# A change to a kernel

A Trainium2 kernel in raw Bass. Each change is traced through the code before it is run; then its result is given, and at the end why.

## The inputs

From the reference program:

~~~python
D_MODEL = 1024
BATCH = 1
SEQ = 1024
DEPTH = 1
CHUNK = 64
N_MIXERS = 2
D_FF = 2816
N_Q_HEADS = 16
N_KV_HEADS = 4
HEAD_DIM = 64
GQA_GROUP = N_Q_HEADS // N_KV_HEADS
Q_DIM = N_Q_HEADS * HEAD_DIM
KV_DIM = N_KV_HEADS * HEAD_DIM
QKV_DIM = Q_DIM + 2 * KV_DIM
WINDOW = 128
WINDOW_CHUNKS = WINDOW // CHUNK
N_PREV_CHUNKS = WINDOW_CHUNKS - 1
KEY_SPAN = WINDOW_CHUNKS * CHUNK
EXPAND = 2
D_INNER = EXPAND * D_MODEL
SSM_HEAD_DIM = 64
SSM_HEADS = D_INNER // SSM_HEAD_DIM
SSM_GROUPS = 8
HEADS_PER_GROUP = SSM_HEADS // SSM_GROUPS
D_STATE = 128
CONV_WIDTH = 4
CONV_DIM = D_INNER + 2 * SSM_GROUPS * D_STATE
IN_PROJ_DIM = D_INNER + CONV_DIM + SSM_HEADS
DT_MIN = 0.001
DT_MAX = 0.1
NORM_EPS = 1e-6
kernel_name = "hybrid_swa_sink_mamba2_macaron"
_drawn_inputs = setup_inputs
def setup_inputs(seed: int = 0) -> dict:
    key = jax.random.key(seed)
    ks = iter(jax.random.split(key, 40))
    n_attn = (DEPTH + N_MIXERS - 1) // N_MIXERS
    n_ssm = (DEPTH + N_MIXERS - 2) // N_MIXERS
    f32 = jnp.float32
    def nrm(shape, fan_in):
        return jax.random.normal(next(ks), shape, f32) * fan_in ** -0.5
    def gain(shape):
        return 1.0 + 0.02 * jax.random.normal(next(ks), shape, f32)
    def small(shape, s=0.01):
        return s * jax.random.normal(next(ks), shape, f32)
    x = jax.random.normal(next(ks), (BATCH, SEQ, D_MODEL), f32)
    u = jax.random.uniform(next(ks), (n_ssm, SSM_HEADS), f32)
    dt0 = jnp.exp(u * (math.log(DT_MAX) - math.log(DT_MIN)) + math.log(DT_MIN))
    dt_bias = dt0 + jnp.log(-jnp.expm1(-dt0))
    a_log = jnp.log(jax.random.uniform(next(ks), (n_ssm, SSM_HEADS), f32, 1.0, 16.0))
    return {
        "x": x,
        "ffn1_norm": gain((DEPTH, D_MODEL)),
        "ffn1_w_gate": nrm((DEPTH, D_MODEL, D_FF), D_MODEL),
        "ffn1_w_up": nrm((DEPTH, D_MODEL, D_FF), D_MODEL),
        "ffn1_w_down": nrm((DEPTH, D_FF, D_MODEL), D_FF),
        "mix_norm": gain((DEPTH, D_MODEL)),
        "ffn2_norm": gain((DEPTH, D_MODEL)),
        "ffn2_w_gate": nrm((DEPTH, D_MODEL, D_FF), D_MODEL),
        "ffn2_w_up": nrm((DEPTH, D_MODEL, D_FF), D_MODEL),
        "ffn2_w_down": nrm((DEPTH, D_FF, D_MODEL), D_FF),
        "attn_w_qkv": nrm((n_attn, D_MODEL, QKV_DIM), D_MODEL),
        "attn_b_qkv": small((n_attn, QKV_DIM)),
        "attn_sinks": small((n_attn, N_Q_HEADS), 0.5),
        "attn_w_o": nrm((n_attn, Q_DIM, D_MODEL), Q_DIM),
        "attn_b_o": small((n_attn, D_MODEL)),
        "ssm_w_in": nrm((n_ssm, D_MODEL, IN_PROJ_DIM), D_MODEL),
        "ssm_conv_w": nrm((n_ssm, CONV_WIDTH, CONV_DIM), CONV_WIDTH),
        "ssm_conv_b": small((n_ssm, CONV_DIM)),
        "ssm_dt_bias": dt_bias,
        "ssm_a_log": a_log,
        "ssm_d": gain((n_ssm, SSM_HEADS)),
        "ssm_norm": gain((n_ssm, D_INNER)),
        "ssm_w_out": nrm((n_ssm, D_INNER, D_MODEL), D_INNER),
        "final_norm": gain((D_MODEL,)),
    }
def setup_inputs(seed=0):
    import zlib
    import numpy as np
    out = dict(_drawn_inputs(seed))
    spreads = {}
    factors = {'ffn1_norm': 6.908,
     'mix_norm': 8.0,
     'ffn2_norm': 21.663,
     'attn_b_qkv': 5.3,
     'attn_sinks': 8.0,
     'attn_b_o': 46.32,
     'final_norm': 8.441}
    for name, (base, spread) in spreads.items():
        noise = np.random.default_rng([zlib.crc32(name.encode()), seed]).standard_normal(out[name].shape)
        drawn = base * np.exp(spread * noise) if base else spread * noise
        out[name] = __import__('jax').numpy.asarray(drawn.astype(out[name].dtype))
    for name, factor in factors.items():
        out[name] = (out[name] * factor).astype(out[name].dtype)
    return out
~~~

## The kernel

This version passes the check below. Parts that the changes do not touch are left out, as marked.

~~~python
from contextlib import ExitStack
import concourse.bass as bass
from concourse import mybir
P = 128
T, D, F = 1024, 1024, 2816
TT, KD = T // P, D // P
HALF = 512
GROUP = 2 * P
GROUPS = F // GROUP
HEADS, KV_HEADS, DH, CHUNK = 16, 4, 64, 64
KV_DIM = KV_HEADS * DH
EPS = 1e-6
RING = 4
# ... lines 14 to 17 left out
A11, A12, S2, S3, S1, A22, S4, A21 = range(8)
PRODUCTS = 7
# ... lines 20 to 37 left out
N_FFN1, N_MIX, N_FFN2, N_FINAL = 0, TT, 2 * TT, 3 * TT
N_FFN = [N_FFN1, N_FFN2]
QKV_TILES = [("v", 0, 0), ("v", 1, 0)] + [t for i in range(2)
                                          for t in [("k", i, 0)] + [("q", i, e) for e in range(4)]]
# ... lines 42 to 49 stand in the diff
    return (0, 5) if group < 4 else (4, 5)
def qkv_done(n):
    half, j = divmod(n, 12)
# ... lines 53 to 73 stand in the diff
def trunk(nc, x, ffn1_norm, ffn1_w_gate, ffn1_w_up, ffn1_w_down, mix_norm, ffn2_norm,
          ffn2_w_gate, ffn2_w_up, ffn2_w_down, w_qkv, b_qkv, sinks, w_o, b_o, final_norm, out):
    ctx = ExitStack()
    base = -(-nc.sbuf_base // 64) * 64
    def at(name, kb, shape, dt=F32, skip=0):
        return nc.alloc_sbuf_tensor_at(name, shape, dt, offset=base + kb * KB + skip)
    x_res = at("x_res", 0, [P, TT, D])
    hT = at("hT", 32, [P, 2, 2, KD, HALF], F32R)
    w = at("w", 96, [P, 6, 2, KD * P], F32R)
# ... lines 83 to 89 left out
    hn = at("hn", 192, [P, 4, D])
# ... lines 91 to 93 left out
    norm_w = at("norm_w", 208, [P, D])
    q_T = {key: at(f"q_T{key[0]}{key[1]}", 96 + 8 * slot, [P, HALF // CHUNK, 4, CHUNK])
           for key, slot in Q_SLOT.items()}
    forms = at("forms", 32, [P, PRODUCTS, 2, 4, HALF], F32R)
    stage = [at("stage_g", 144, [P, KD, GROUP]), at("stage_u", 152, [P, KD, GROUP])]
    early = [[168, 172], [176, 180], [160, 164]]
    low, high = [[0, 4], [8, 12]], [[16, 20], [24, 28]]
    slot_kb = [early + low + high, early + high + low]
    slot = [[[at(f"slot{q}{k}{m}", slot_kb[q][k][m], [P, 2, 4, P], F32R) for m in range(2)]
# ... lines 103 to 109 stand in the diff
    buf = [at(f"buf{b}", 192 + 2 * b, [P, HALF]) for b in range(7)]
    down_w = [at(f"down_w{r}", kb, [P, GROUPS, HALF]) for r, kb in enumerate((32, 96, 118, 152))]
    B11, B21, B12, B22 = range(4)
    a_ring = [at(f"a_ring{r}", 64 + 4 * r if r < 4 else 158 + 4 * r, [P, 2, HALF], F32R) for r in range(SPLITS)]
    a_raw = [at(f"a_raw{r}", (64 + 4 * r if r < 4 else 158 + 4 * r) + 2, [P, HALF]) for r in range(SPLITS)]
    b_ring = [at(f"b_ring{r}", 80 + 4 * r if r < 4 else 166 + 4 * r, [P, 2, HALF], F32R) for r in range(SPLITS)]
    junk_mix = at("junk_mix", 140, [P, D])
    ident = at("ident", 212, [P, P])
    v_bias = at("v_bias", 212, [P, KV_DIM], skip=512)
# ... lines 119 to 131 left out
    with ctx:
        def sem(name):
            return ctx.enter_context(nc.semaphore(name))
        def bank(name):
            return ctx.enter_context(nc.psum_tensor(name, [P, HALF], F32))
        banks = [bank(f"bank{n}") for n in range(8)]
        x_loaded = [sem(f"x_loaded{t}") for t in range(TT)]
        spilled = [sem(f"spilled{t}") for t in range(TT)]
# ... lines 140 to 171 left out
        square_done = sem("square_done")
        var_done = sem("var_done")
# ... lines 174 to 181 stand in the diff
        turned = sem("turned")
        hT_hi_done = sem("hT_hi_done")
# ... lines 184 to 199 left out
        pv_done = sem("pv_done")
# ... lines 201 to 206 left out
        def nth(i, per, start):
            return i * per + start
# ... lines 209 to 214 stand in the diff
                engine.wait_ge(down_full, 28 * q + 4 * p + 4)
            else:
# ... lines 217 to 219 left out
        def _(sp):
            def row_of(vector):
                return vector.rearrange("(o n) -> o n", o=1).broadcast_to([P, D])
            def load_norm(vector, norms_before):
                if norms_before:
                    sp.wait_ge(hn_done, norms_before)
# ... lines 226 to 231 left out
            def load_x(source, t):
                sp.dma_start(x_res[:, t, :], source[t * P:(t + 1) * P, :]).then_inc(x_loaded[t], 16)
            def spill_x(t):
                sp.wait_ge(ring_free, RING + (R_O + O_UNITS if t < 4 else R_O + 2 * O_UNITS - 2 * (TT - 1 - t)))
                sp.dma_start(x_mid[t * P:(t + 1) * P, :], x_res[:, t, :]).then_inc(spilled[t], 16)
            def load_down_w(q, r, c):
                two, dh = [(0, 0), (1, 0), (0, 1), (1, 1)][r]
                g = slice(4 * c, min(4 * c + 4, GROUPS))
                rows = downs[q].rearrange("(g two p) n -> two p g n", two=2, p=P)
# ... lines 241 to 385 left out
            for n in range(TT - 1):
                t = tile_of(N_FINAL + n)
                sp.wait_ge(hn_done, N_FINAL + n + 1)
                sp.dma_start(out[t * P:(t + 1) * P, :], hn[:, n % 4, :]).then_inc(stored[n % 4], 16)
            t = tile_of(N_FINAL + TT - 1)
            for dh in range(2):
                sp.wait_ge(last_finished, dh + 1)
                cols = slice(dh * HALF, (dh + 1) * HALF)
                sp.dma_start(out[t * P:(t + 1) * P, cols], hn[:, (TT - 1) % 4, cols]).then_inc(stored[(TT - 1) % 4], 16)
            for s in range(4):
                sp.wait_ge(stored[s], 16 * (TT // 4 + (1 if s == (TT - 1) % 4 else 0)))
        @block.gpsimd
        def _(pool):
            pool.memset(ident[:, :], 0.0).then_inc(ident_ready, 1)
# ... lines 400 to 429 stand in the diff
                pool.wait_ge(hn_done, N_MIX + t + 1)
                pool.tensor_tensor(x_res[:, t, :], x_res[:, t, :], b_o_row[:, :], ALU.add).then_inc(b_o_added, 1)
            pool.memset(v_at[0:64, 0, :], 0.0).then_inc(v_zeroed, 1)
            for b in range(32):
# ... lines 434 to 436 left out
                    pool.wait_ge(probs_zeroed, b + 1 if b < 8 else b - 5)
# ... lines 438 to 445 stand in the diff
                mm = None
                for n, ((w_hi, w_lo), (m_hi, m_lo)) in enumerate(parts):
                    for v, (lhs, rhs) in enumerate(((w_hi, m_hi), (w_hi, m_lo), (w_lo, m_hi))):
                        mm = pe.matmul(psum, lhs, rhs, start=(first and n == 0 and v == 0),
                                       stop=(last and n == len(parts) - 1 and v == 2),
                                       skip_group_check=True)
                return mm
            def columns(slot_, half, ks):
# ... lines 454 to 492 stand in the diff
                    pe.wait_ge(hidden_done, 4 * GROUPS * q + (1 if p == 4 else 2))
                three_passes(banks[m if p in (0, 1, 4, 5) else 2 + m][:, :],
                             [((slot[q][b][m][:, 0, kt, :], slot[q][b][m][:, 1, kt, :]),
                               (forms[:, FORM_AT[form], 0, kt, :], forms[:, FORM_AT[form], 1, kt, :]))
                              for kt in range(4)], p % 2 == 0, p % 2 == 1).then_inc(gate_up_done, 1)
            def gate_up_step(q, i, g0, k, m, first=False):
                others = others_before(q, g0)
# ... lines 500 to 506 stand in the diff
                    pe.wait_ge(hidden_done, 4 * GROUPS * q + (3 if k == 0 else 4))
                elif k == 0:
                    pe.wait_ge(hidden_done if m else silu_done, nth(i, 4, 4 * (GROUPS * q + g0)))
                elif k == 1:
                    pe.wait_ge(block_summed, nth(i, 6, 6 * others - 1 + m))
                elif k in (2, 4, 6):
                    pe.wait_ge(part_copied, nth(i, 6, 6 * others + k - 1 + m))
                elif k in (3, 5):
                    pe.wait_ge(block_summed, nth(i, 6, 6 * others + k - 2 + m))
                three_passes(banks[y_bank if k in (1, 3, 5) else x_bank][:, :],
                             [((slot[q][k][m][:, 0, kt, :], slot[q][k][m][:, 1, kt, :]),
                               (forms[:, k, 0, kt, :], forms[:, k, 1, kt, :])) for kt in range(4)],
                             k in (0, 1, 3), k in (1, 5, 6)).then_inc(gate_up_done, 1)
            def group(q, i, g0):
# ... lines 521 to 553 stand in the diff
            def down_tile(q, n, j):
                p, g = divmod(n, GROUPS)
                r = n % SPLITS
                rows = slice(j * P, (j + 1) * P)
                if g == 0 and p >= 2:
                    pe.wait_ge(down_free, 28 * q + 4 * (p - 2) + j + 1)
                mm = three_passes(banks[4 * (1 - p % 2) + j][:, :],
                                  [((a_ring[r][:, 0, rows], a_ring[r][:, 1, rows]),
                                    (b_ring[r][:, 0, :], b_ring[r][:, 1, :]))],
                                  g == 0 and p in (0, 1, 3), g == GROUPS - 1 and p in (1, 5, 6))
                if g == GROUPS - 1:
                    mm.then_inc(down_full, 1)
                elif j == 3 and (n < LAST_STEPS or not q):
                    mm.then_inc(down_step, 1)
# ... lines 568 to 589 left out
            def turn(t):
                if t == 0:
                    pe.wait_ge(down_free, 24)
                elif t >= 2:
                    pe.wait_ge(hT_ready, t - 1)
                pe.wait_ge(hn_done, N_MIX + t + 1)
                for k in range(KD):
                    mm = pe.transpose(banks[2 * (t % 2) + k // 4][:, (k % 4) * P:(k % 4 + 1) * P],
# ... lines 598 to 604 stand in the diff
                if j == 0:
# ... lines 606 to 609 left out
                three_passes(banks[4 + r % RING][:, 0:KV_DIM],
# ... lines 611 to 613 left out
            def qk_unit(half, j, part=None):
# ... lines 615 to 619 left out
                mm = three_passes(banks[4 + r % RING][:, :], columns(QKV_SLOT[j % 3], half, ks),
                                  part != 1, part != 0)
                if part != 0:
                    mm.then_inc(ring_full, 1)
            def o_unit(half, n):
                g, rest = divmod(n, 8)
                j, dh = divmod(rest, 2)
                rows = slice(j * P, (j + 1) * P)
# ... lines 628 to 637 left out
            def scores(u):
# ... lines 639 to 642 left out
                for s in range(2):
                    rows = slice(64 * s, 64 * s + 64)
                    for cc in range(2):
                        c = 2 * (4 * half + j) + cc
                        for pair in range(2):
                            lhs = q_T[half, i][rows, 2 * j + cc, 2 * pair:2 * pair + 2, :].rearrange("p e q -> p (e q)")
                            col = (2 * cc + pair) * P
                            if c == 0:
                                for n in range(2):
                                    mm = pe.matmul(banks[s][:, col + 64 * n:col + 64 * n + 64], lhs,
                                                   k_T[rows, i, 0:64], start=True, stop=True)
                            else:
                                mm = pe.matmul(banks[s][:, col:col + P], lhs,
                                               k_T[rows, i, 64 * (c - 1):64 * (c + 1)], start=True, stop=True)
                    mm.then_inc(scores_done, 1)
            def turn_probs(u):
                for s in range(2):
# ... lines 660 to 665 left out
                    for block_ in range(4):
                        mm = pe.transpose(banks[2 + s][:, block_ * P:(block_ + 1) * P], probs[:, b % 4, block_, :], ident[:, :])
                    mm.then_inc(probs_turned, 1)
            def times_v(u):
                pe.wait_ge(v_split_done, u + 1)
                for s in range(2):
                    pe.wait_ge(probs_T_ready, 2 * u + s + 1)
                    for cc in range(2):
                        cols = slice(cc * 256, (cc + 1) * 256)
                        mm = three_passes(banks[2 + s][:, cols],
# ... lines 676 to 685 left out
            pe.wait_ge(hT_ready, TT)
# ... lines 687 to 714 left out
            times_v(15)
# ... lines 716 to 723 stand in the diff
            def hi_of(stage_, slot_view):
                act.activation(slot_view, stage_, ACT.Copy).then_inc(proj_hi, 1)
            def square_to(m, dst):
# ... lines 727 to 730 left out
                act.activation(dst, x_res[:, tile_of(m), :], ACT.Square,
                               accum_out=stat[:, SS, m % 4:m % 4 + 1]).then_inc(square_done, 1)
            def root(m, tiles=1):
                act.wait_ge(var_done, m + tiles)
# ... lines 735 to 742 stand in the diff
                    act.wait_ge(ring_full, R_O + 2 * O_UNITS)
# ... lines 744 to 751 stand in the diff
                    if q and b < 2:
                        act.wait_ge(v_split_done, 16)
                    elif q and b == 2:
                        act.wait_ge(proj_ready, S_O + 16)
                    elif b == 3:
                        act.wait_ge(hn_done, N_FFN[q] + 6)
                        if q:
                            act.wait_ge(spilled[4], 16)
                            act.wait_ge(spilled[5], 16)
                    src = stage[m][:, 4 * (b % 2):4 * (b % 2) + 4, P * (b // 2):P * (b // 2) + P]
                    act.activation(slot[q][b][m][:, 0, :, :], src, ACT.Copy).then_inc(slot_hi, 1)
            def plain_silu(q, c):
                act.wait_ge(gate_up_done, steps_before(q, 1) - 16 + 4 * c + 3)
                act.wait_ge(hn_done, N_FFN[q] + (7 if c < 2 else 8))
                if q:
                    act.wait_ge(spilled[6 if c < 2 else 7], 16)
                act.activation(hidden_first[q][c][:, :], banks[2 * (c % 2)][:, :], ACT.Silu).then_inc(silu_done, 1)
            def slot_hi_of(q, i, g0, k, first=False):
                for m in range(2):
                    if k in (0, 1, 6):
                        act.wait_ge(gate_up_loaded, nth(i, 32, 32 * (GROUPS * q + g0 + 1)))
# ... lines 773 to 779 stand in the diff
                    else:
                        act.wait_ge(slot_sum, nth(i, 8, 8 * others_before(q, g0)
                                                  + (FIRST_SUM if first else SUM_BEFORE)[k] + m + 1))
                        src = raw[q][k][m][:, :, :]
                    act.activation(slot[q][k][m][:, 0, :, :], src, ACT.Copy).then_inc(slot_hi, 1)
            def copy_part(q, i, g0, c):
# ... lines 786 to 791 left out
                act.activation(buf[c][:, :], banks[m][:, :], ACT.Copy).then_inc(part_copied, 1)
# ... lines 793 to 796 left out
            def silu_last(q, i, g0):
# ... lines 798 to 800 left out
                act.activation(buf[6][:, :], banks[0][:, :], ACT.Silu).then_inc(silu_done, 1)
            def down_hi_of(q, n):
# ... lines 803 to 806 left out
                act.activation(a_ring[r][:, 0, :], a_raw[r][:, :], ACT.Copy).then_inc(down_hi, 1)
                src = [B11, B21, B11, B12, B12, B21, B22][p]
                if p in (0, 1, 6):
                    act.wait_ge(down_w_loaded[src][g // 4], 16 * (q + 1))
# ... lines 811 to 815 left out
                act.activation(b_ring[r][:, 0, :], down_w[src][:, g, :], ACT.Copy).then_inc(down_hi, 1)
# ... lines 817 to 849 left out
            def first_groups(q):
                m = N_FFN[q] + 4
                def square(j):
                    if q:
                        act.wait_ge(ring_free, RING + R_O + 2 * O_UNITS - 2 * (3 - j))
                        if j == 0:
                            act.wait_ge(pv_done, 32)
                    else:
                        act.wait_ge(x_loaded[tile_of(m + j)], 16)
                    square_to(m + j, hn[:, j, :])
                def his(first, last):
                    for v in range(first, last):
# ... lines 862 to 898 stand in the diff
                with act.Fori(0, GROUPS - 3) as i:
                    group(q, i, 2)
                group(q, 0, GROUPS - 1, last=True)
            act.wait_ge(started, 1)
            act.activation(stat[:, R0, 0:1], stat[:, RSTD, 0:1], ACT.Sqrt)
            for j in range(4):
# ... lines 905 to 912 stand in the diff
                loads[n % 2] += 32 if QKV_TILES[n % 12][0] == "q" else 16
# ... lines 914 to 967 left out
            def exps(u):
                half, i, j = u // 8, u % 8 // 4, u % 4
                for s in range(2):
# ... lines 971 to 976 left out
                    first = [n for n in range(4) if u % 4 == 0 and u < 8 and n < 2]
# ... lines 978 to 1004 left out
            def take_outputs(u):
                half, i, j = u // 8, u % 8 // 4, u % 4
                for s in range(2):
                    b = 2 * u + s
                    rows = slice(64 * s, 64 * s + 64)
# ... lines 1010 to 1056 left out
                square_to(N_FFN2 + t, junk[:, :])
            root(N_FFN2, 4)
            take_outputs(15)
            hi_wo(12)
# ... lines 1061 to 1070 stand in the diff
            def square_final(n):
                act.wait_ge(down_free, 28 + 20 + n + 1)
# ... lines 1073 to 1075 left out
            root(N_FINAL)
# ... lines 1077 to 1088 left out
        def _(dve):
# ... lines 1090 to 1094 left out
            def lo_of(n, stage_, hi, lo):
                dve.wait_ge(proj_hi, n + 1)
                dve.tensor_tensor(lo, stage_, hi.bitcast(F32), ALU.subtract).then_inc(proj_ready, 1)
# ... lines 1098 to 1118 left out
            def normed(m, dst):
                dve.wait_ge(norm_w_loaded, 16 * (m // TT + 1))
                dve.wait_ge(rstd_done, m + 1)
                dve.scalar_tensor_tensor(out=dst, in0=x_res[:, tile_of(m), :], scalar=stat[:, RSTD, m % 4:m % 4 + 1],
                                         in1=norm_w[:, :], op0=ALU.mult, op1=ALU.mult).then_inc(hn_done, 1)
            def normed_form(q, j):
                m = N_FFN[q] + j
                if q and j < 4:
                    dve.wait_ge(spilled[tile_of(m)], 16)
                normed(m, h_of(q, m))
            def finish(n):
                m = N_FINAL + n
                dve.wait_ge(rstd_done, m + 1)
                dve.wait_ge(norm_w_loaded, 16 * (m // TT + 1))
                dve.wait_ge(stored[n % 4], 16 * (n // 4))
                for dh in range(2):
                    cols = slice(dh * HALF, (dh + 1) * HALF)
                    dve.scalar_tensor_tensor(out=hn[:, n % 4, cols], in0=x_res[:, tile_of(m), cols],
# ... lines 1137 to 1148 stand in the diff
                    src = stage[m][:, 4 * (b % 2):4 * (b % 2) + 4, P * (b // 2):P * (b // 2) + P]
                    dve.tensor_tensor(slot[q][b][m][:, 1, :, :], src, slot[q][b][m][:, 0, :, :].bitcast(F32),
                                      ALU.subtract).then_inc(slot_ready, 1)
            def plain_hidden(q, c):
                dve.wait_ge(silu_done, 4 * GROUPS * q + c + 1)
                dve.wait_ge(gate_up_done, steps_before(q, 1) - 16 + 4 * c + 4)
                h = hidden_first[q][c][:, :]
                dve.tensor_tensor(h, h, banks[2 * (c % 2) + 1][:, :], ALU.mult).then_inc(hidden_done, 1)
            def plain_sums(q, part):
                n = 4 * GROUPS * q
# ... lines 1159 to 1166 stand in the diff
                    dve.wait_ge(hidden_summed, n + 1)
                    dve.tensor_tensor(buf[2][:, :], buf[0][:, :], h11[:, :], ALU.subtract).then_inc(hidden_summed, 1)
                    dve.wait_ge(hidden_summed, n + 3)
                    dve.tensor_tensor(buf[3][:, :], h12[:, :], buf[2][:, :], ALU.subtract).then_inc(hidden_summed, 1)
            def slot_sums(q, i, g0, k, first=False):
                n = GROUPS * q + g0
                sums = 8 * others_before(q, g0)
                for m in range(2):
                    b11, b12 = stage[m][:, 0:4, 0:P], stage[m][:, 0:4, P:GROUP]
                    b21, b22 = stage[m][:, 4:8, 0:P], stage[m][:, 4:8, P:GROUP]
                    dve.wait_ge(gate_up_loaded, nth(i, 32, 32 * (n + 1)))
                    if not first:
                        dve.wait_ge(gate_up_done, nth(i, 14, steps_before(q, g0 - 1) + 2 * k + m + 1))
# ... lines 1180 to 1186 stand in the diff
                            dve.wait_ge(buf_stored[BUF_OF[form]], 16 * n)
                    if k == 3:
                        src, src2, op = b22, b12, ALU.subtract
                    elif k == 2:
                        dve.wait_ge(slot_sum, nth(i, 8, sums + SUM_BEFORE[S3] + m + 1))
                        src, src2, op = raw[q][3][m][:, :, :], b11, ALU.add
                    elif k == 4:
                        src, src2, op = b12, b11, ALU.subtract
                    else:
                        dve.wait_ge(slot_sum, nth(i, 8, sums + SUM_BEFORE[S2] + m + 1))
                        src, src2, op = b21, raw[q][2][m][:, :, :], ALU.subtract
                    dve.tensor_tensor(raw[q][k][m][:, :, :], src, src2, op).then_inc(slot_sum, 1)
            def slot_lo_of(q, i, g0, k, first=False):
                for m in range(2):
                    dve.wait_ge(slot_hi, nth(i, 14, slots_before(q, g0) + (FIRST_BEFORE if first else HI_BEFORE)[k] + m + 1))
                    if k in (0, 1, 6):
                        src = stage[m][:, 0 if k == 0 else 4:4 if k == 0 else 8, P if k == 6 else 0:GROUP if k == 6 else P]
                    else:
                        src = raw[q][k][m][:, :, :]
                    dve.tensor_tensor(slot[q][k][m][:, 1, :, :], src, slot[q][k][m][:, 0, :, :].bitcast(F32),
                                      ALU.subtract).then_inc(slot_ready, 1)
            def sum_block(q, i, g0, c, m):
# ... lines 1209 to 1211 left out
                dve.tensor_tensor(buf[b][:, :], buf[b][:, :], banks[2 + m][:, :], ALU.add).then_inc(block_summed, 1)
            def hidden(q, i, g0, c):
# ... lines 1214 to 1219 left out
                else:
                    dve.wait_ge(gate_up_done, nth(i, 14, steps_before(q, g0) + 14))
                    dve.tensor_tensor(buf[6][:, :], buf[6][:, :], banks[1][:, :], ALU.mult).then_inc(hidden_done, 1)
# ... lines 1223 to 1234 left out
            def down_lo_of(q, n):
                r = n % SPLITS
                p, g = divmod(n, GROUPS)
                src = down_w[[B11, B21, B11, B12, B12, B21, B22][p]][:, g, :]
# ... lines 1239 to 1244 left out
            def down_sum(q, kind, g):
                before = 4 * GROUPS * q
                if kind == "T3":
                    dve.wait_ge(down_w_loaded[B12][g // 4], 16 * (q + 1))
                    dve.wait_ge(down_w_loaded[B22][g // 4], 16 * (q + 1))
                    to, src, op = B12, (B22, B12), ALU.subtract
                elif kind == "T2":
                    dve.wait_ge(down_w_summed, before + 2 * g + 1)
                    dve.wait_ge(down_ready, 2 * STEPS * q + 2 * (g + 1))
                    to, src, op = B11, (B12, B11), ALU.add
                elif kind == "T4":
                    dve.wait_ge(down_w_summed, before + 2 * GROUPS)
                    dve.wait_ge(down_ready, 2 * STEPS * q + 2 * (GROUPS + g + 1))
                    to, src, op = B21, (B21, B11), ALU.subtract
                else:
                    dve.wait_ge(down_ready, 2 * STEPS * q + 2 * (3 * GROUPS + g + 1))
                    to, src, op = B12, (B22, B11), ALU.subtract
# ... lines 1262 to 1315 left out
            def first_groups(q, before):
                m = N_FFN[q] + 4
                def los(first, last):
                    for v in range(first, last):
                        form_lo_of(q, v)
                def scale(j):
                    rstd(m + j)
                    normed_form(q, 4 + j)
                plain_lo(q, 0)
                if not q:
                    los(4, 8)
                plain_lo(q, 1)
                before(0)
                variance(m)
                before(1)
                variance(m + 1)
                scale(0)
                before(2)
                scale(1)
# ... lines 1335 to 1368 stand in the diff
                with dve.Fori(0, GROUPS - 3) as i:
                    group(q, i, 2)
                group(q, 0, GROUPS - 1, last=True)
# ... lines 1372 to 1388 left out
            for j in range(4):
                variance(j)
                rstd(j)
                normed_form(0, j)
            for v in range(4):
                form_lo_of(0, v)
            feed_forward(0, lambda j: None)
            dve.wait_ge(bias_loaded, 8 * 16)
            for cc in range(2):
# ... lines 1398 to 1401 left out
            def norm_back(t):
                for h in range(2):
                    dve.wait_ge(hT_hi_done, 2 * t + h + 1)
                    rows = slice((t % 4) * P, (t % 4 + 1) * P)
# ... lines 1406 to 1409 left out
            def take_v(half, j):
                r = R_QKV + half * QKV_UNITS + j
                dve.wait_ge(ring_full, r + 1)
                dve.tensor_tensor(v_at[:, 2 * (4 * half + j) + 1, :], banks[4 + r % RING][:, 0:KV_DIM],
                                  v_bias[:, :], ALU.add).then_inc(ring_free, 1)
            def take_qk(half, j):
# ... lines 1416 to 1418 left out
                src = banks[4 + r % RING][:, :]
# ... lines 1420 to 1620 left out
~~~

## The check

Each version is built for the chip and then run in the instruction-level simulator with its race detector on. The run must end, and the outputs must be finite and agree with the reference within bounds. A version can fail by a data race, a semaphore race, a deadlock, NaN or inf, wrong values, a read of memory that it has not written, or a refusal by the build. The simulator fills memory that was never written with NaN and refuses most reads of bytes that still belong to an earlier tile. The race detector takes semaphore waits and drains, with what follows from them, as order. Queue order serves between TensorE's matmuls and transposes, except in the row-tile case below; on another engine it does not order a compute instruction's write after an earlier compute instruction's read, whatever the distance. It also counts as data races, when nothing orders them, two engines on one PSUM bank and 32-partition quadrant, reads included; two matmuls from different row tiles of one tiling mode into one bank and quadrant; and two Pool instructions in which different Q7 cores both read or both write the same 16 partitions, the cores being counted from each operand's start partition. A wait on an engine's compute instruction covers its earlier compute instructions. Most reads of SBUF or PSUM bytes last written under another tensor's name are refused, padding included.

## Change 1, to the kernel above

~~~diff
--- before.py
+++ after.py
@@ -42,8 +42,10 @@
 QKV_SLOT = [1, 3, 5]
 Q_SLOT = {(0, 0): 4, (0, 1): 0, (1, 0): 2, (1, 1): 4}
 SPLIT_AHEAD = [[16], [17], [18], [19, 20], [21], [22], [23], []]
-UNITS = 32
-PAIR_UNITS = [S3, S2, S1]
+FORMS = 32
+TURNED = 16
+SUM_FORMS = [S2, S3, S1, S4]
+FORMS_FOR = {A11: 8, A12: 8, S2: 20, S3: 24, S1: 28, A22: 16, S4: 32}
 def o_slots(group):
     if group % 2 == 0:
         return 1, 3
@@ -53,21 +55,21 @@
     return R_QKV + half * QKV_UNITS + (4 if j < 2 else 4 + j - 1)
 def tile_of(m):
     return (m + 4) % TT if m < N_MIX or m >= N_FINAL else m % TT
-def unit_of(v):
+def form_of(v):
     if v < 8:
         return v // 4, v % 4
     if v < 16:
         return (A21, A22)[v % 2], (v - 8) // 2
-    return (PAIR_UNITS[(v - 16) % 3], (v - 16) // 3) if v < 28 else (S4, v - 28)
+    return SUM_FORMS[(v - 16) // 4], v % 4
 def steps_before(q, g0):
     return 14 * (GROUPS * q + g0) + 2 * (q + 1)
 def slots_before(q, g0):
     return 14 * (GROUPS * q + g0) - 6 * (q + 1)
 def others_before(q, g0):
     return (GROUPS - 1) * q + g0 - 1
-def unit_bank(q, v):
+def turn_bank(q, v):
     return 2 + v % 2 if q and v < 8 else 4 + v % 4
-def unit_before(q, v):
+def turned_before(q, v):
     if q and v < 8:
         return v - 2 if v >= 2 else None
     return v - 4 if v >= (12 if q else 4) else None
@@ -103,7 +105,7 @@
              for k in range(PRODUCTS)] for q in range(2)]
     raw = [[[at(f"raw{q}{k}{m}", slot_kb[q][k][m] + 2, [P, 4, P]) for m in range(2)]
             for k in range(PRODUCTS)] for q in range(2)]
-    nat = at("nat", 184, [P, 4, HALF])
+    s2_raw = at("s2_raw", 184, [P, 4, HALF])
     FORM_AT = [A11, A12, S2, S3, S1, A22, S4, S4]
     hidden_first = [[at(f"hidden_first{q}{b}", slot_kb[q][4][0] + 2 * b, [P, HALF]) for b in range(4)] for q in range(2)]
     junk = at("junk", 184, [P, D])
@@ -174,8 +176,9 @@
         root_done = sem("root_done")
         rstd_done = sem("rstd_done")
         hn_done = sem("hn_done")
-        nat_done = sem("nat_done")
         form_turned = sem("form_turned")
+        form_kept = sem("form_kept")
+        form_summed = sem("form_summed")
         form_hi = sem("form_hi")
         form_ready = sem("form_ready")
         last_finished = sem("last_finished")
@@ -209,6 +212,14 @@
         def h_of(q, m):
             j = m - N_FFN[q]
             return x_res[:, tile_of(m), :] if j < 4 else hn[:, j - 4, :]
+        def kept(q, form, j):
+            return x_res[:, tile_of(N_FFN[q] + j), form * HALF:(form + 1) * HALF]
+        def form_raw(q, form, j):
+            if form == S2:
+                return s2_raw[:, j, :]
+            return kept(q, A12, j) if form == S4 else hn[:, j, 0:HALF] if form == S3 else hn[:, j, HALF:D]
+        def form_summed_at(q, form, j):
+            return 16 * q + (8 if form in (S1, S4) else 0) + 2 * j + (2 if form in (S2, S4) else 1)
         def down_consumed(engine, q, n):
             p, g = divmod(n, GROUPS)
             if g == GROUPS - 1:
@@ -400,30 +411,6 @@
             pool.wait_ge(ident_ready, 1)
             pool.affine_select(out=ident[:, :], in_=ident[:, :], compare_op=ALU.not_equal, fill=1.0,
                                base=0, pattern=[[-1, P]], channel_multiplier=1).then_inc(ident_ready, 1)
-            def natural_sums(q, j):
-                n = 16 * q + 4 * j
-                h1, h2 = h_of(q, N_FFN[q] + j), h_of(q, N_FFN[q] + 4 + j)
-                def unit_free(u):
-                    if u >= 4:
-                        pool.wait_ge(form_turned, UNITS * q + 16 + u - 3)
-                unit_free(3 * j)
-                pool.tensor_tensor(nat[:, 3 * j % 4, :], h1[:, 0:HALF], h2[:, 0:HALF], ALU.subtract
-                                   ).then_inc(nat_done, 1)
-                pool.wait_ge(nat_done, n + 1)
-                unit_free(3 * j + 1)
-                s2 = nat[:, (3 * j + 1) % 4, :]
-                pool.tensor_tensor(s2, h2[:, HALF:D], nat[:, 3 * j % 4, :], ALU.subtract).then_inc(nat_done, 1)
-                unit_free(3 * j + 2)
-                pool.tensor_tensor(nat[:, (3 * j + 2) % 4, :], h2[:, 0:HALF], h2[:, HALF:D], ALU.add
-                                   ).then_inc(nat_done, 1)
-                pool.wait_ge(nat_done, n + 2)
-                pool.tensor_tensor(h1[:, HALF:D], h1[:, HALF:D], s2, ALU.subtract).then_inc(nat_done, 1)
-            def first_forms(q):
-                pool.wait_ge(hn_done, N_FFN[q] + TT)
-                pool.wait_ge(form_turned, UNITS * q + 8)
-                for j in range(4):
-                    natural_sums(q, j)
-            first_forms(0)
             pool.wait_ge(b_o_loaded, 16)
             pool.wait_ge(turned, TT)
             for t in range(TT):
@@ -438,8 +425,6 @@
                 pool.tensor_tensor(probs[:, b % 4], probs[:, b % 4],
                                    soft_inv[:, b % 4, :].rearrange("p (j o) -> p j o", o=1).broadcast_to([P, 4, P]),
                                    ALU.mult).then_inc(probs_ready, 1)
-            pool.wait_ge(pv_done, 32)
-            first_forms(1)
         @block.tensor
         def _(pe):
             def three_passes(psum, parts, first, last):
@@ -454,39 +439,32 @@
                 return [((w_k[:, slot_, 0, k, :], w_k[:, slot_, 1, k, :]),
                          (hT[:, half, 0, k, :], hT[:, half, 1, k, :]))
                         for k in ks]
-            def turn_unit(q, v):
-                form, j = unit_of(v)
-                m1, m2 = N_FFN[q] + j, N_FFN[q] + 4 + j
-                before = unit_before(q, v)
+            def turn_block(q, v):
+                form, j = form_of(v)
+                m = N_FFN[q] + (4 + j if form in (A21, A22) else j)
+                before = turned_before(q, v)
                 if before is not None:
-                    pe.wait_ge(form_ready, UNITS * q + before + 1)
+                    pe.wait_ge(form_ready, FORMS * q + before + 1)
+                    if before < 8:
+                        pe.wait_ge(form_kept, 8 * q + before + 1)
+                    else:
+                        pe.wait_ge(form_summed, form_summed_at(q, S2, (before - 8) // 2))
                 elif q and v == 0:
                     pe.wait_ge(o_ready, 32)
                 elif q and v == 8:
                     pe.wait_ge(ring_free, RING + R_O + 2 * O_UNITS)
                 if v == 0 and not q:
                     pe.wait_ge(ident_ready, 2)
-                if form in PAIR_UNITS:
-                    k = PAIR_UNITS.index(form)
-                    pe.wait_ge(nat_done, 16 * q + 4 * j + k + 1)
-                    src = nat[:, (3 * j + k) % 4, :]
-                elif form == S4:
-                    pe.wait_ge(nat_done, 16 * q + 4 * j + 4)
-                    src = h_of(q, m1)[:, HALF:D]
-                elif form in (A21, A22):
-                    pe.wait_ge(hn_done, m2 + 1)
-                    src = h_of(q, m2)[:, 0:HALF] if form == A21 else h_of(q, m2)[:, HALF:D]
-                else:
-                    pe.wait_ge(hn_done, m1 + 1)
-                    src = h_of(q, m1)[:, form * HALF:(form + 1) * HALF]
+                pe.wait_ge(hn_done, m + 1)
+                half = 0 if form in (A11, A21) else HALF
                 for k in range(4):
-                    mm = pe.transpose(banks[unit_bank(q, v)][:, k * P:(k + 1) * P], src[:, k * P:(k + 1) * P],
-                                      ident[:, :])
+                    mm = pe.transpose(banks[turn_bank(q, v)][:, k * P:(k + 1) * P],
+                                      h_of(q, m)[:, half + k * P:half + (k + 1) * P], ident[:, :])
                 mm.then_inc(form_turned, 1)
             def plain_step(q, p, m):
                 form, b = PLAIN[p]
                 pe.wait_ge(slot_ready, slots_before(q, 1) - 8 + 2 * b + m + 1)
-                pe.wait_ge(form_ready, UNITS * q + [4, 8, 8, 8, 16, 16, 16, 16][p])
+                pe.wait_ge(form_ready, FORMS * q + [4, 8, 8, 8, 16, 16, 16, 16][p])
                 if p == 0 and q:
                     pe.wait_ge(exp_done, 32)
                 if p in (4, 6):
@@ -500,7 +478,7 @@
                 x_bank, y_bank = m, 2 + m
                 if first:
                     pe.wait_ge(slot_ready, slots_before(q, 1) + FIRST_BEFORE[k] + m + 1)
-                    pe.wait_ge(form_ready, UNITS * q + (16 if k in (A11, A12, A22) else 32 if k == S4 else 28))
+                    pe.wait_ge(form_ready, FORMS * q + FORMS_FOR[k])
                 else:
                     pe.wait_ge(slot_ready, nth(i, 14, slots_before(q, g0) + LO_BEFORE[k] + m + 1))
                 if k in (0, 1) and first:
@@ -521,33 +499,25 @@
                 for k in range(PRODUCTS):
                     for m in range(2):
                         gate_up_step(q, i, g0, k, m)
-            def units(q, first, last):
+            def blocks(q, first, last):
                 for v in range(first, last):
-                    turn_unit(q, v)
+                    turn_block(q, v)
             def first_groups(q):
-                for p in range(2):
+                plain_step(q, 0, 0)
+                plain_step(q, 0, 1)
+                plain_step(q, 1, 0)
+                blocks(q, 8, 10)
+                plain_step(q, 1, 1)
+                blocks(q, 10, 12)
+                plain_step(q, 2, 0)
+                plain_step(q, 2, 1)
+                blocks(q, 12, 14)
+                plain_step(q, 3, 0)
+                blocks(q, 14, 16)
+                plain_step(q, 3, 1)
+                for p in range(4, 8):
                     for m in range(2):
                         plain_step(q, p, m)
-                plain_step(q, 2, 0)
-                units(q, 8, 12)
-                plain_step(q, 2, 1)
-                units(q, 12, 14)
-                plain_step(q, 3, 0)
-                units(q, 14, 16)
-                plain_step(q, 3, 1)
-                plain_step(q, 4, 0)
-                plain_step(q, 4, 1)
-                units(q, 16, 19)
-                plain_step(q, 5, 0)
-                units(q, 19, 22)
-                plain_step(q, 5, 1)
-                plain_step(q, 6, 0)
-                units(q, 22, 25)
-                plain_step(q, 6, 1)
-                plain_step(q, 7, 0)
-                units(q, 25, 28)
-                plain_step(q, 7, 1)
-                units(q, 28, 32)
                 for k in range(PRODUCTS):
                     for m in range(2):
                         gate_up_step(q, 0, 1, k, m, True)
@@ -598,7 +568,7 @@
                                       hn[:, t % 4, k * P:(k + 1) * P], ident[:, :])
                 mm.then_inc(turned, 1)
             for v in range(8):
-                turn_unit(0, v)
+                turn_block(0, v)
             feed_forward(0, turn)
             def v_unit(half, j):
                 r = R_QKV + half * QKV_UNITS + j
@@ -716,8 +686,8 @@
             for n in range(8, 32):
                 o_unit(1, n)
                 if n in (14, 17, 20, 23):
-                    turn_unit(1, 2 * ((n - 14) // 3))
-                    turn_unit(1, 2 * ((n - 14) // 3) + 1)
+                    turn_block(1, 2 * ((n - 14) // 3))
+                    turn_block(1, 2 * ((n - 14) // 3) + 1)
             feed_forward(1, None)
         @block.scalar
         def _(act):
@@ -735,8 +705,13 @@
                 act.activation(stat[:, R0, m % 4:m % 4 + tiles], stat[:, RVAR, m % 4:m % 4 + tiles],
                                ACT.Sqrt).then_inc(root_done, tiles)
             def form_hi_of(q, v):
-                form, j = unit_of(v)
-                act.wait_ge(form_turned, UNITS * q + v + 1)
+                form, j = form_of(v)
+                if v < TURNED:
+                    act.wait_ge(form_turned, TURNED * q + v + 1)
+                    src = banks[turn_bank(q, v)][:, :]
+                else:
+                    act.wait_ge(form_summed, form_summed_at(q, form, j))
+                    src = form_raw(q, form, j)
                 if q and v == 0:
                     act.wait_ge(ring_full, R_O + O_UNITS)
                 if q and v == 8:
@@ -744,8 +719,10 @@
                 if v == 28:
                     act.wait_ge(gate_up_done, steps_before(q, 1) - 2)
                 act.activation(forms[:, FORM_AT[form], 0, :, j * P:(j + 1) * P],
-                               banks[unit_bank(q, v)][:, :].rearrange("p (k c) -> p k c", k=4), ACT.Copy
-                               ).then_inc(form_hi, 1)
+                               src.rearrange("p (k c) -> p k c", k=4), ACT.Copy).then_inc(form_hi, 1)
+            def keep(q, v):
+                act.wait_ge(form_turned, TURNED * q + v + 1)
+                act.activation(kept(q, *form_of(v)), banks[turn_bank(q, v)][:, :], ACT.Copy).then_inc(form_kept, 1)
             def plain_hi(q, b):
                 for m in range(2):
                     act.wait_ge(gate_up_loaded, 32 * (GROUPS * q + 1))
@@ -773,7 +750,7 @@
                         if not first:
                             act.wait_ge(gate_up_done, nth(i, 14, steps_before(q, g0 - 1) + 2 * k + m + 1))
                         elif k == 6:
-                            act.wait_ge(form_turned, UNITS * (q + 1))
+                            act.wait_ge(form_ready, FORMS * (q + 1))
                         else:
                             act.wait_ge(gate_up_done, steps_before(q, 1) - 16 + 2 * (4 + k) + m + 1)
                         src = stage[m][:, 0 if k == 0 else 4:4 if k == 0 else 8, P if k == 6 else 0:GROUP if k == 6 else P]
@@ -862,37 +839,38 @@
                         form_hi_of(q, v)
                 plain_hi(q, 0)
                 if not q:
+                    keep(q, 3)
                     his(4, 8)
                 plain_hi(q, 1)
                 square(0)
                 square(1)
                 root(m)
                 root(m + 1)
+                if not q:
+                    for v in range(4, 8):
+                        keep(q, v)
                 plain_hi(q, 2)
                 square(2)
+                root(m + 2)
                 his(8, 10)
-                root(m + 2)
                 plain_hi(q, 3)
                 square(3)
-                his(10, 12)
                 root(m + 3)
-                his(12, 14)
                 plain_silu(q, 0)
-                his(14, 16)
+                his(10, 16)
                 plain_silu(q, 1)
-                his(16, 19)
+                his(16, 24)
                 slot_hi_of(q, 0, 1, 0, True)
-                his(19, 22)
+                plain_silu(q, 2)
                 slot_hi_of(q, 0, 1, 1, True)
-                plain_silu(q, 2)
-                his(22, 28)
+                his(24, 28)
                 plain_silu(q, 3)
                 slot_hi_of(q, 0, 1, 2, True)
                 slot_hi_of(q, 0, 1, 3, True)
+                his(28, 32)
                 slot_hi_of(q, 0, 1, 6, True)
                 slot_hi_of(q, 0, 1, 5, True)
-                his(28, 32)
-                act.wait_ge(nat_done, 16 * (q + 1))
+                act.wait_ge(form_ready, FORMS * q + FORMS_FOR[S1])
                 group(q, 0, 1, first=True)
             def feed_forward(q):
                 first_groups(q)
@@ -905,8 +883,11 @@
                 act.wait_ge(x_loaded[tile_of(j)], 16)
                 square_to(j, junk[:, :])
                 root(j)
-            for v in range(4):
+            for v in range(3):
                 form_hi_of(0, v)
+            for v in range(3):
+                keep(0, v)
+            form_hi_of(0, 3)
             feed_forward(0)
             loads = [0, 0]
             def hi_qkv(n):
@@ -1061,10 +1042,12 @@
             hi_wo(13)
             for v in range(4):
                 form_hi_of(1, v)
+                keep(1, v)
             hi_wo(14)
             hi_wo(15)
             for v in range(4, 8):
                 form_hi_of(1, v)
+                keep(1, v)
             feed_forward(1)
             for n in range(SPLITS, 72):
                 down_hi_of(1, n)
@@ -1137,12 +1120,28 @@
                                              scalar=stat[:, RSTD, m % 4:m % 4 + 1], in1=norm_w[:, cols],
                                              op0=ALU.mult, op1=ALU.mult).then_inc(last_finished, 1)
             def form_lo_of(q, v):
-                form, j = unit_of(v)
-                dve.wait_ge(form_hi, UNITS * q + v + 1)
+                form, j = form_of(v)
+                dve.wait_ge(form_hi, FORMS * q + v + 1)
+                src = banks[turn_bank(q, v)][:, :] if v < TURNED else form_raw(q, form, j)
                 rows = slice(j * P, (j + 1) * P)
-                dve.tensor_tensor(forms[:, FORM_AT[form], 1, :, rows],
-                                  banks[unit_bank(q, v)][:, :].rearrange("p (k c) -> p k c", k=4),
+                dve.tensor_tensor(forms[:, FORM_AT[form], 1, :, rows], src.rearrange("p (k c) -> p k c", k=4),
                                   forms[:, FORM_AT[form], 0, :, rows].bitcast(F32), ALU.subtract).then_inc(form_ready, 1)
+            def form_sums(q, j):
+                a21, a22 = banks[turn_bank(q, 8 + 2 * j)][:, :], banks[turn_bank(q, 9 + 2 * j)][:, :]
+                dve.wait_ge(form_kept, 8 * q + j + 1)
+                dve.wait_ge(form_turned, TURNED * q + 8 + 2 * j + 2)
+                dve.tensor_tensor(form_raw(q, S3, j), kept(q, A11, j), a21, ALU.subtract).then_inc(form_summed, 1)
+                dve.wait_ge(form_summed, form_summed_at(q, S3, j))
+                if q and j == 0:
+                    dve.wait_ge(pv_done, 32)
+                dve.tensor_tensor(form_raw(q, S2, j), a22, form_raw(q, S3, j), ALU.subtract).then_inc(form_summed, 1)
+            def form_last_sums(q, j):
+                dve.wait_ge(form_summed, form_summed_at(q, S2, j))
+                dve.tensor_tensor(form_raw(q, S1, j), kept(q, A11, j), form_raw(q, S2, j), ALU.add
+                                  ).then_inc(form_summed, 1)
+                dve.wait_ge(form_kept, 8 * q + 4 + j + 1)
+                dve.tensor_tensor(form_raw(q, S4, j), kept(q, A12, j), form_raw(q, S2, j), ALU.subtract
+                                  ).then_inc(form_summed, 1)
             def plain_lo(q, b):
                 for m in range(2):
                     dve.wait_ge(slot_hi, slots_before(q, 1) - 8 + 2 * b + m + 1)
@@ -1159,8 +1158,7 @@
                 h11, h12, h21, h22 = hidden_first[q]
                 if part == 0:
                     dve.wait_ge(hidden_done, n + 4)
-                    dve.wait_ge(nat_done, 16 * (q + 1))
-                    dve.wait_ge(form_turned, UNITS * q + 16)
+                    dve.wait_ge(form_ready, FORMS * q + FORMS_FOR[S1])
                     dve.tensor_tensor(buf[0][:, :], h21[:, :], h22[:, :], ALU.add).then_inc(hidden_summed, 1)
                     dve.tensor_tensor(buf[4][:, :], h11[:, :], h21[:, :], ALU.subtract).then_inc(hidden_summed, 1)
                 else:
@@ -1180,7 +1178,7 @@
                     elif k in (2, 3):
                         dve.wait_ge(gate_up_done, steps_before(q, 1) - 16 + 2 * (4 + k) + m + 1)
                     elif k == 5:
-                        dve.wait_ge(form_turned, UNITS * (q + 1))
+                        dve.wait_ge(form_ready, FORMS * (q + 1))
                     else:
                         dve.wait_ge(hidden_summed, 4 * n)
                         for form in (A11, A12, A22):
@@ -1335,34 +1333,38 @@
                 before(3)
                 plain_lo(q, 2)
                 variance(m + 2)
+                scale(2)
                 los(8, 10)
-                scale(2)
+                form_sums(q, 0)
                 plain_lo(q, 3)
                 variance(m + 3)
+                scale(3)
+                plain_hidden(q, 0)
                 los(10, 12)
-                scale(3)
-                los(12, 14)
-                plain_hidden(q, 0)
-                los(14, 16)
+                form_sums(q, 1)
+                los(12, 16)
+                form_sums(q, 2)
+                form_sums(q, 3)
                 plain_hidden(q, 1)
-                los(16, 19)
+                los(16, 24)
                 slot_lo_of(q, 0, 1, 0, True)
-                los(19, 22)
+                plain_hidden(q, 2)
                 slot_lo_of(q, 0, 1, 1, True)
-                plain_hidden(q, 2)
-                los(22, 28)
+                for j in range(4):
+                    form_last_sums(q, j)
+                los(24, 28)
                 plain_hidden(q, 3)
                 slot_sums(q, 0, 1, 3, True)
                 slot_sums(q, 0, 1, 2, True)
                 plain_sums(q, 0)
-                slot_sums(q, 0, 1, 5, True)
                 slot_lo_of(q, 0, 1, 2, True)
                 plain_sums(q, 1)
                 slot_lo_of(q, 0, 1, 3, True)
+                los(28, 32)
                 slot_lo_of(q, 0, 1, 6, True)
+                slot_sums(q, 0, 1, 5, True)
                 slot_lo_of(q, 0, 1, 5, True)
                 slot_sums(q, 0, 1, 4, True)
-                los(28, 32)
                 group(q, 0, 1, first=True)
             def feed_forward(q, before):
                 first_groups(q, before)
~~~

### Trace

1. The hunks in order.
- Constants: `FORMS`, `TURNED`, `SUM_FORMS`, `FORMS_FOR`. The sum forms now run S2 (v 16-19), S3 (20-23), S1 (24-27), S4 (28-31).
- Helpers: `form_of`, `turn_bank`, `turned_before`. The bank formula is unchanged.
- `nat` becomes `s2_raw` at 184 KB. Semaphore `nat_done` goes; `form_kept` and `form_summed` come.
- `kept`, `form_raw` and `form_summed_at` place raw forms in `x_res`, `s2_raw` and `hn`.
- Pool loses `natural_sums` and `first_forms`.
- PE turns only 16 blocks per q, with waits on `form_ready`, `form_kept` and `form_summed`.
- ACT: `form_hi_of` reads PSUM for v < 16 and SBUF above; new `keep` copies banks for v < 8 into `x_res`; schedule reordered.
- DVE: `form_lo_of` changed likewise; new `form_sums` and `form_last_sums`; schedule and free-waits reordered.

2. Counts of `form_summed`. All four `form_sums` precede `form_last_sums`. For q=0 the first four emit S3,S2 pairs at 1,2 / 3,4 / 5,6 / 7,8; the last four emit S1,S4 at 9,10 through 15,16. `form_summed_at` gives S3 j=0: 1, S2 j=3: 8, S1 j=0: 9, S4 j=3: 16. For q=1 the base is 16. The numbers agree, and DVE alone increments.

3. Counts of `form_turned` and `form_ready`. PE turns v 0-15, so `TURNED * q + v + 1` is 1..16, then 17..32. DVE still produces 32 `form_ready` per q. `FORMS_FOR` gives A22 16, S2 20, S3 24, S1 28, S4 32, which matches `form_of`.

4. Are the raw places free when written? `form_raw(q, S3, j)` is `hn[:, j, 0:HALF]`, holding h of block 4+j. PE reads it in v = 8+2j and 9+2j. `form_sums` waits `form_turned, TURNED * q + 8 + 2 * j + 2`, covering both transposes: 10 for j=0, q=0, and 16 for j=3. S1 takes the other half of the same row, so it is also covered. In q=1, S2 waits `pv_done, 32`.

5. Is `buf` over `hn` safe? `buf[0]` (192 KB) is S3 j=0 and `buf[4]` (200 KB) is S3 j=2. `plain_sums` part 0 waits `form_ready` 28, after S3 and S1 have had both hi and lo taken. ACT waits for the same count before `group`. Slots 5 and 6 lie over kept tiles (q=0: 16-32 KB; q=1: 0-16 KB); their first writes wait for `form_ready` at `FORMS * (q + 1)`, when S4 is consumed. These are closed.

6. Could a cycle form? PE v=10 needs `form_kept` 7; keeps 4-7 stand on ACT before `plain_hi(q, 2)`. PE v=12 needs `form_summed` 2, from `form_sums(q, 0)`, which comes after los(8,10) and so needs hi 8,9. PE v=14 needs sum 4, after los(10,12). ACT gives hi 10,11 after `plain_silu(q, 0)`, which needs `gate_up_done` 3 of the plain steps, from PE's steps p=0,1. `plain_hidden(q, 1)` comes after the sums, and `plain_silu(q, 1)` after his(10,16). ACT's `slot_hi_of` k=6 wants `form_ready` 32, and DVE's los(28,32) stands before its `slot_lo_of` k=6, with ACT's his(28,32) also earlier. No cycle shows in the printed lines.

7. Do DVE's sums collide with ACT in PSUM? `form_sums(q, 0)` reads banks 4 and 5 after los(8,10), whose waits cover ACT's hi of v=8 and 9. j=1 reads 6 and 7 after los(10,12); j=2,3 follow los(12,16). Each bank's refill v+4 waits `form_summed`. Closed.

8. Does `keep` collide with DVE in PSUM? Its lines:
`act.wait_ge(form_turned, TURNED * q + v + 1)`
`act.activation(kept(q, *form_of(v)), banks[turn_bank(q, v)][:, :], ACT.Copy)`
On DVE, `form_lo_of` has
`dve.wait_ge(form_hi, FORMS * q + v + 1)` and reads `banks[turn_bank(q, v)][:, :]`.
For q=0, v=0 both read bank 4 on all 128 partitions. ACT issues hi 0, hi 1, hi 2, keep 0, keep 1, keep 2, hi 3. DVE's lo 0 may start once `form_hi` is 1. Does keep 0 wait for lo 0? It waits `form_turned` 1, raised by PE before either read. Does lo 0 wait for keep 0? It waits `form_hi` 1, raised before keep 0 is issued.

9. Could another wait supply the order? PE's turn of v=4 waits both `form_ready` 1 and `form_kept` 1, which orders the refill of bank 4 after both readers but not one reader against the other. ACT between hi 0 and keep 0 waits only `form_turned` 2 and 3; PE's turns of v=1 and 2 wait on no `form_ready`. DVE before lo 0 has only norms, then `form_hi`. The pair stays unordered.

10. A later case, q=1: ACT runs `form_hi_of(1, v)` followed at once by `keep(1, v)`. For v=0, hi raises `form_hi` to 33, and nothing orders DVE lo 0's read of bank 2 against ACT's copy from bank 2. In q=0, keep 3 after `plain_hi` has the same missing edge against lo 3 on bank 7.

11. Is a read against a read a fault? The Trainium skill's PSUM page says that ScalarE and VectorE reads of one bank and quadrant at once raise `PSUM_COLLISION`, and that the colliding readers mostly get wrong data. The check counts such reads too. The different SBUF destinations do not help.

12. Weighing: semaphore counts, buffer reuse and progress hold in the printed lines. The unordered ACT and DVE reads of a turned block's bank exist on every schedule, first with v=0 of q=0 on bank 4 and again in q=1 on banks 2 and 3. The forecast is a data race report of a PSUM bank conflict between `keep` and `form_lo_of`.

Verdict before the run: it fails with a data race (chance of passing: 10 in 100).

### Result

The version failed with a data race.

~~~text
PsumBankConflict: PSUM bank conflict (core 0): DVE READ(bank4) and the earlier Activation READ(bank4) both use PSUM bank 4, partitions 0-31, and nothing orders them: the earlier instruction is Activation instruction #13 and engine DVE is only synchronized with Activation instructions through #10.
Prior Instruction I-7088 : ACT Activation wait:S[form_turned]>=1 out=[dt.float32@x_res_49_set+4096:[[8192, 128], [1, 512]]] in=[dt.float32@bank4_set:[[512, 128], [1, 512]], 0, 1, 0] func=ActivationFunctionType.Copy  update:S[form_kept]++1
Current Instruction I-9410 : DVE TensorTensor wait:S[form_hi]>=1 out=[dt.float32r@forms_67_set+2048:[[28672, 128], [512, 4], [1, 128]]] in=[dt.float32@bank4_set:[[512, 128], [1, 512]], dt.float32@forms_67_set:[[28672, 128], [512, 4], [1, 128]]] op=AluOpType.subtract  update:S[form_ready]++1
~~~

## Trying a fix

Step 8 found this: I-7088 is `keep(0, 0)` (`form_turned` 1), I-9410 is `form_lo_of(0, 0)` (`form_hi` 1), both reading bank4; DVE knows Activation only through #10, not #13. Each pair needs one order: `form_ready` before keeping for q=0, `form_kept` before lo for q=1 (step 10).

~~~diff
--- before.py
+++ after.py
@@ -722,4 +722,6 @@
                                src.rearrange("p (k c) -> p k c", k=4), ACT.Copy).then_inc(form_hi, 1)
             def keep(q, v):
+                if not q:
+                    act.wait_ge(form_ready, v + 1)
                 act.wait_ge(form_turned, TURNED * q + v + 1)
                 act.activation(kept(q, *form_of(v)), banks[turn_bank(q, v)][:, :], ACT.Copy).then_inc(form_kept, 1)
@@ -1123,4 +1125,6 @@
                 form, j = form_of(v)
                 dve.wait_ge(form_hi, FORMS * q + v + 1)
+                if q and v < 8:
+                    dve.wait_ge(form_kept, 8 * q + v + 1)
                 src = banks[turn_bank(q, v)][:, :] if v < TURNED else form_raw(q, form, j)
                 rows = slice(j * P, (j + 1) * P)
~~~

For q=0 `keep` follows the lo reader; its printed predecessors never need that keep. The opposite direction would lock there, since keeps 4 to 7 follow `root(m)`, whose variance follows `los(4, 8)`. For q=1 each keep directly follows its hi, so DVE's wait adds no cycle, and `form_ready` 40 now also guards banks 2 and 3 before `plain_step` 2. No memory is added. A fault in left-out lines remains the main risk. Chance of passing: 77 in 100.

The patched version read memory that it had not written, or went out of bounds.

~~~text
RuntimeError: Attempt to read data for sbuf tensor raw020_102 (id: 59) accessed memory that's potentially conflicting with
  - slot020_74 (line 81, 
~~~

### A second try, on top of the first

The bank conflict is gone; the run met another fault that it hid. `raw020` is the upper half of `slot020`: `slot_kb[0][2][0]` is 160, so raw lies at 162 KB, exactly where `slot_lo_of` writes `slot[q][2][m][:, 1]`. The message is cut after `slot020_74`. The change moved `slot_sums(q, 0, 1, 5, True)` behind `slot_lo_of(q, 0, 1, 2, True)`, yet its final branch reads `raw[q][2][m]`, already replaced by the lo part. The sum must come before that lo. It also waits for `form_ready` at `FORMS * (q + 1)`, so DVE's own `los(28, 32)` must precede it; restoring the sum alone would deadlock. Sum 2 reads raw 3 before lo 3, and sum 4 reads only the stage, so no other printed sum has the slip.

~~~diff
--- before.py
+++ after.py
@@ -1362,10 +1362,10 @@
                 slot_sums(q, 0, 1, 2, True)
                 plain_sums(q, 0)
+                los(28, 32)
+                slot_sums(q, 0, 1, 5, True)
                 slot_lo_of(q, 0, 1, 2, True)
                 plain_sums(q, 1)
                 slot_lo_of(q, 0, 1, 3, True)
-                los(28, 32)
                 slot_lo_of(q, 0, 1, 6, True)
-                slot_sums(q, 0, 1, 5, True)
                 slot_lo_of(q, 0, 1, 5, True)
                 slot_sums(q, 0, 1, 4, True)
~~~

Sum 5 now reads raw 2 before its lo overwrites it. Sum order 3, 2, 5, 4 and lo order 2, 3, 6, 5 stay, so the counts hold. ACT reaches `his(28, 32)` through slot hi 2 and 3, which need only sums 2 and 3; its `gate_up_done` wait needs plain steps alone, so no cycle shows. Left-out waits or another hidden overlap in the new schedule could still fail the run. Chance of passing: 80 in 100.

The patched version passed the check.

The run confirms that both faults are gone in the simulator; it was not run on a chip. The patch cures them. Two waits order the readers of one bank, though for `keep` 4 to 7 of q=0 `root(m)` already did. ScalarE's keeps 0 to 3 now wait for VectorE's lo, and `slot_lo_of` 2 now stands behind S4's `los(28, 32)`, whose hi waits for the first fourteen plain steps. The q=1 wait was not tested alone.

## Why change 1 failed

The first rule is in the check and the message: two engines on one bank and quadrant need an order, reads included. The old kernel had only hi and lo on the bank, and `form_hi` ordered them. The Trainium skill's PSUM page measures ScalarE-read with VectorE-read as `PSUM_COLLISION` with mostly wrong data, so a chip is exposed when the reads overlap; not run.

The second rule is also in the check: most reads of bytes last written under another tensor's name are refused. A raw sum and the lo half of its slot share bytes, so every other reader of the raw sum must come before that lo. Before the change `slot_sums` 5 stood ahead of `slot_lo_of` 2. It could, because it waited for TensorE's turns, while `los(28, 32)` came near the end. With S4 now read from SBUF, sum 5 waits for `form_ready`, and the change moved it behind both. On a chip the queue would run lo 2 first, and sum 5 would take lo values for S2.

The trace in hindsight. The forecast was right about the first fault. Steps 8 and 9 decided it, and both hold. Step 10's keep 3 on bank 7 is likewise unordered, but keeps 4 to 7 in q=0 are protected: ScalarE's `root(m)` waits a variance that VectorE issues after `los(4, 8)`. Step 10's q=1 case rests on VectorE's los for v below 8, which are left out, and the failing run stopped before it.

Step 12's "buffer reuse" does not hold in the printed lines: the second message names `raw020` and `slot020`, and VectorE's printed order has sum 5 reading raw 2 after `slot_lo_of` 2 has replaced it. Step 5 traced where slots 5 and 6 are written, but no step followed what the moved `slot_sums` 5 reads. The pass shows progress only for the patched order, in which `los(28, 32)` stands earlier than in the order that step 6 traced.

To carry over. When a change adds an access to a PSUM bank and quadrant that another engine also uses, reads included, look for an order between the two accesses themselves; where both are reads, a wait that makes TensorE's refill follow both does not supply it. When a change moves an instruction, check also that what it reads has not been overwritten in between.
